# A change to a kernel

A Trainium2 kernel in Tile. Each change is traced through the code before it is run; then its result is given, and at the end why.

## The inputs

From the reference program:

~~~python
D_MODEL = 1024
BATCH = 1
SEQ = 256
DEPTH = 2
N_MIXERS = 2
N_HEADS = 16
HEAD_DIM = D_MODEL // N_HEADS
MOBA_BLOCK = 256
MOBA_TOPK = 3
Q_CHUNK = 64
CONV_WIDTH = 31
D_FF = 2816
N_SUB = 3
N_ATTN = (DEPTH + 1) // 2
N_CONV = DEPTH // 2
EPS = 1e-6
kernel_name = "moba_conformer_conv_hybrid_adaln"
_drawn_inputs = setup_inputs
def setup_inputs(seed: int = 0) -> dict:
    key = jax.random.key(seed)
    ks = jax.random.split(key, 24)
    D = D_MODEL
    nrm = lambda k, shape, fan_in: jax.random.normal(k, shape, jnp.float32) * (fan_in ** -0.5)
    small = lambda k, shape, s: jax.random.normal(k, shape, jnp.float32) * s
    return {
        "x": jax.random.normal(ks[0], (BATCH, SEQ, D), jnp.float32),
        "c": jax.random.normal(ks[1], (BATCH, D), jnp.float32),
        "norm_g": 1.0 + small(ks[2], (DEPTH, N_SUB, D), 0.02),
        "ada_w": nrm(ks[3], (DEPTH, D, N_SUB * 3 * D), D),
        "ada_b": small(ks[4], (DEPTH, N_SUB * 3 * D), 0.02),
        "ffn_w_in": nrm(ks[5], (DEPTH, 2, D, 2 * D_FF), D),
        "ffn_w_out": nrm(ks[6], (DEPTH, 2, D_FF, D), D_FF),
        "attn_w_qkv": nrm(ks[7], (N_ATTN, D, 3 * N_HEADS * HEAD_DIM), D),
        "attn_g_q": 1.0 + small(ks[8], (N_ATTN, HEAD_DIM), 0.02),
        "attn_g_k": 1.0 + small(ks[9], (N_ATTN, HEAD_DIM), 0.02),
        "attn_w_o": nrm(ks[10], (N_ATTN, N_HEADS * HEAD_DIM, D), N_HEADS * HEAD_DIM),
        "conv_w_pw1": nrm(ks[11], (N_CONV, D, 2 * D), D),
        "conv_b_pw1": small(ks[12], (N_CONV, 2 * D), 0.02),
        "conv_w_dw": nrm(ks[13], (N_CONV, CONV_WIDTH, D), CONV_WIDTH),
        "conv_b_dw": small(ks[14], (N_CONV, D), 0.02),
        "conv_ln_g": 1.0 + small(ks[15], (N_CONV, D), 0.02),
        "conv_ln_b": small(ks[16], (N_CONV, D), 0.02),
        "conv_w_pw2": nrm(ks[17], (N_CONV, D, D), D),
        "conv_b_pw2": small(ks[18], (N_CONV, D), 0.02),
    }
def setup_inputs(seed=0):
    import zlib
    import numpy as np
    out = dict(_drawn_inputs(seed))
    spreads = {}
    factors = {'norm_g': 3.196,
     'attn_g_q': 8.0,
     'attn_g_k': 8.0,
     'conv_b_pw1': 8.0,
     'conv_b_dw': 6.927,
     'conv_ln_g': 8.0,
     'conv_ln_b': 8.0,
     'conv_b_pw2': 5.934}
    for name, (base, spread) in spreads.items():
        noise = np.random.default_rng([zlib.crc32(name.encode()), seed]).standard_normal(out[name].shape)
        drawn = base * np.exp(spread * noise) if base else spread * noise
        out[name] = __import__('jax').numpy.asarray(drawn.astype(out[name].dtype))
    for name, factor in factors.items():
        out[name] = (out[name] * factor).astype(out[name].dtype)
    return out
~~~

## The kernel

This version passes the check below. Parts that the changes do not touch are left out, as marked.

~~~python
from contextlib import ExitStack
import concourse.bass as bass
import concourse.tile as tile
from concourse import mybir
from concourse.masks import make_identity
from concourse._compat import with_exitstack
F32 = mybir.dt.float32
F32R = mybir.dt.float32r
AF = mybir.ActivationFunctionType
ALU = mybir.AluOpType
AX = mybir.AxisListType
P = 128
D = 1024
T = 256
KT = D // P
DFF = 2816
NC = DFF // 256
H = 16
CW = 31
EPS = 1e-6
RAW = 6
RING = 6
PUMP = (1.75, 1.8, 1.65, 1.6, 1.6, 1.75)
AHEAD = (1, 2, 1, 1, 1, 1)
PUMP_LOOP = 5
IDLE_START = 20
IDLE_SUMS = 4
IDLE_FIRST = 12
MASKED = 1e30
class Unit:
    def __init__(self, parts, uses=2):
        self.parts, self.uses = parts, uses
        self.hi = self.lo = None
        self.ready = 0
class Vec:
    def __init__(self, layer, sub, kind):
        self.layer, self.sub, self.kind = layer, sub, kind
        self.base = (sub * 3 + kind) * D
        self.acc = self.out = None
        self.phase = 0
class Trunk:
    def __init__(self, ctx, tc, a):
        self.tc, self.nc, self.a = tc, tc.nc, a
        def pool(name, bufs=1, **kw):
            return ctx.enter_context(tc.tile_pool(name=name, bufs=bufs, **kw))
        self.const = pool("const")
        self.rawp = pool("rawp", RAW)
        self.hlp = pool("hlp", RING)
        self.keep = pool("keep")
        self.two = pool("two", 2)
        self.ps = pool("ps", 1, space=bass.MemoryType.PSUM)
        self.vecs = {(l, s, k): Vec(l, s, k) for l in range(2) for s in range(3) for k in range(3)}
# ... lines 53 to 57 left out
    def plan(self):
        a, V = self.a, self.vecs
        stream = []
        def pair_unit(w, c0, n, u):
            nk = 1024 // n
            width = DFF if w.shape[1] == 2 * DFF else D
            rows = w[u * nk * P : (u + 1) * nk * P, :].rearrange("(k p) n -> p k n", p=P)
            view = lambda s: (lambda x: x.rearrange("p (k s n) -> p k s n", s=2, n=n)[:, :, s, :])
            return Unit([([rows[:, :, c : c + n]], view(s)) for s, c in enumerate((c0, c0 + width))])
        def early_unit(w, c0, u):
            rows = w[u * 512 : (u + 1) * 512, :].rearrange("(k p) n -> p k n", p=P)
            return Unit([
                ([rows[:, 2 * s : 2 * s + 2, c : c + 256] for c in (c0, c0 + DFF)], half(s)) for s in range(2)
            ])
        def half(s):
            return lambda x: x[:, s * 1024 : s * 1024 + 1024]
        def col_unit(w, c0, u):
            rows = w[u * 512 : (u + 1) * 512, c0 : c0 + 512].rearrange("(k p) n -> p k n", p=P)
            return Unit([([rows[:, 2 * s : 2 * s + 2, :]], half(s)) for s in range(2)])
        def row_unit(w, j):
            rows = w[j * 256 : (j + 1) * 256, :].rearrange("(k p) n -> p k n", p=P)
            return Unit([([rows[:, s : s + 1, :]], half(s)) for s in range(2)])
        def put(u):
            for s in range(2):
                stream.append(("w", u, s))
        def ada(phase, *keys):
            for key in keys:
                V[key].phase = phase
            return [e for key in keys for half in range(2) for e in ada_half(key, half)]
        def ada_half(key, half):
            return [("a", V[key], 2 * q, 2, half * 512, 512) for q in range(4)]
        def weave(main, entries, start):
            done = 0
            for i, u in enumerate(main):
                put(u)
                if i >= start:
                    want = -(-len(entries) * (i + 1 - start) // (len(main) - 2 - start))
                    stream.extend(entries[done:want])
                    done = want
        def ffn(l, f):
            win, wout = a["ffn_w_in"][l, f], a["ffn_w_out"][l, f]
            return {
                "up": [[pair_unit(win, c * 256, 256, u) for u in range(2)] for c in range(NC)],
                "down": [row_unit(wout, c) for c in range(NC)],
            }
        def ffn_order(p, c0):
            o = []
            for c in range(c0, NC):
                o += p["up"][c] + ([p["down"][c - 1]] if c else [])
            return o + [p["down"][NC - 1]]
        p0 = ffn(0, 0)
# ... lines 109 to 128 left out
        w1, w2 = a["conv_w_pw1"][0], a["conv_w_pw2"][0]
        pw1 = [pair_unit(w1, b * P, P, 0) for b in range(KT)]
        for u in pw1[4:]:
            u.uses = 1
# ... lines 133 to 138 left out
        self.stream = stream
        self.units = [e[1] for e in stream if e[0] == "w" and e[2] == 0]
        self.raws = []
        self.taken = self.split = self.high = 0
    def issue(self):
        if len(self.raws) == len(self.stream):
            return
        e = self.stream[len(self.raws)]
        raw = self.rawp.tile([P, 1024], F32, name="raw", tag="raw")
        if e[0] == "w":
            srcs = e[1].parts[e[2]][0]
        else:
            _, vec, k0, nk, c0, n = e
            w = self.a["ada_w"][vec.layer].rearrange("(p k) n -> p k n", k=KT)
            srcs = [w[:, k0 : k0 + nk, vec.base + c0 : vec.base + c0 + n]]
        m = len(srcs)
        for i, src in enumerate(srcs):
            dst = raw.rearrange("p (k s n) -> p k s n", s=m, n=src.shape[2])[:, :, i, :]
            self.nc.sync.dma_start(dst, src)
        self.raws.append(raw)
    def step(self, eng=None):
        nc = self.nc
        if self.taken == len(self.stream):
            return False
        e, raw = self.stream[self.taken], self.raws[self.taken]
        if e[0] == "w":
            if self.high <= self.taken and not self.high_part(self.taken):
                return False
            u, s = e[1], e[2]
            hi, lo = (u.parts[s][1](x) for x in (u.hi, u.lo))
            raw = self.like(raw, hi)
            (eng or nc.vector).tensor_tensor(lo, raw, hi.bitcast(F32), op=ALU.subtract)
            u.ready += 1
        else:
            if e[1].phase != self.phase:
                return False
            self.ada_fold(raw, *e[1:])
        self.taken += 1
        self.issue()
        self.high = max(self.high, self.taken)
        while self.high < min(self.taken + AHEAD[self.phase], len(self.raws)) and self.high_part(self.high):
            pass
        return True
    def high_part(self, i):
        e = self.stream[i]
        if e[0] == "w":
            u, s = e[1], e[2]
            if s == 0:
                if self.split >= RING and self.units[self.split - RING].uses:
                    return False
                u.hi = self.hlp.tile([P, 2048], F32R, name="whi", tag="whi")
                u.lo = self.hlp.tile([P, 2048], F32R, name="wlo", tag="wlo")
                self.split += 1
            hi = u.parts[s][1](u.hi)
            self.nc.scalar.activation(hi, self.like(self.raws[i], hi), AF.Copy)
        self.high = i + 1
        return True
    @staticmethod
    def like(raw, view):
        return raw if len(view.shape) == 2 else raw.rearrange("p (k n) -> p k n", k=view.shape[1])
    def need(self, unit, part=1):
        while unit.ready <= part:
            if not self.step():
                raise RuntimeError("the ring is too small for this order")
    def block(self):
        self.run_sums()
        self.credit += self.quota
        while self.credit >= 1:
            self.credit -= 1
            if not self.step():
                self.credit = 0
    def take(self, n=None):
        self.quota = PUMP[self.phase] if n is None else n
    def ada_fold(self, raw, vec, k0, nk, c0, n):
        nc = self.nc
        raw = raw.rearrange("p (k n) -> p k n", n=n)
        if k0 == 0:
            if sum(job[1] == self.column_sum for job in self.sums) > 1:
                self.run_sums(True)
            vec.acc = self.fp.tile([P, n], F32, name="acc", tag="acc", bufs=2)
        dst = vec.acc
        for i in range(nk):
            k = k0 + i
            if k == 0:
                nc.vector.tensor_scalar(dst, raw[:, i, :], self.sc[:, k : k + 1], None, op0=ALU.mult)
            else:
                nc.vector.scalar_tensor_tensor(
                    dst, raw[:, i, :], self.sc[:, k : k + 1], dst, op0=ALU.mult, op1=ALU.add
                )
        if vec.kind == 2 and k0 == 4 and c0 == 0:
            vec.out = self.two.tile([P, D], F32, name="gate", tag="gate")
            nc.sync.dma_start(
                vec.out, self.a["ada_b"][vec.layer : vec.layer + 1, vec.base : vec.base + D].to_broadcast([P, D])
            )
        if k0 + nk == KT:
            if vec.kind < 2:
                self.sums.append([3, self.column_sum, vec, dst, c0])
                return
            while any(job[1] == self.row_sum for job in self.sums):
                self.run_sums(True)
            ah = self.fp.tile([P, 512], F32R, name="ah", tag="ah", bufs=1)
            al = self.fp.tile([P, 512], F32R, name="al", tag="al", bufs=1)
            nc.vector.tensor_copy(ah, dst)
            nc.vector.tensor_tensor(al, dst, ah.bitcast(F32), op=ALU.subtract)
            self.sums.append([3, self.row_sum, vec, ah, al, c0])
    def run_sums(self, force=False):
        for job in self.sums:
            job[0] -= 1
        while self.sums and (force or self.sums[0][0] < 0):
            _, f, *args = self.sums.pop(0)
            f(*args)
    def row_sum(self, vec, ah, al, c):
        nc = self.nc
        ps = self.bank("m")
        nc.tensor.matmul(ps, self.ones, ah, start=True, stop=False)
        nc.tensor.matmul(ps, self.ones, al, start=False, stop=True)
        g = vec.out[:, c : c + 512]
        nc.vector.tensor_tensor(g, ps, g, op=ALU.add)
    def column_sum(self, vec, acc, c):
        nc = self.nc
        ps = self.bank("m")
        for i in range(4):
            nc.tensor.matmul(ps[:, i : i + 1], acc[:, i * P : i * P + P], self.one, start=True, stop=True)
        self.finish(vec, ps[:, 0:4], c)
    def finish(self, vec, src, c, n=4):
        nc = self.nc
        if vec.out is None:
            vec.out = self.const.tile([P, KT], F32, name=f"mod{vec.layer}{vec.sub}{vec.kind}")
        k0 = c // P
        o = vec.out[:, k0 : k0 + n]
        r = (vec.sub * 3 + vec.kind) * KT + k0
        nc.vector.tensor_tensor(o, src, self.abT[vec.layer][:, r : r + n], op=ALU.add)
        if vec.kind == 1:
            g = (vec.layer * 3 + vec.sub) * KT + k0
            nc.vector.scalar_tensor_tensor(o, o, 1.0, self.cols[:, g : g + n], op0=ALU.add, op1=ALU.mult)
    def start(self):
        nc, a, const = self.nc, self.a, self.const
        self.mhalf = const.tile([P, KT], F32, name="mhalf")
        nc.vector.memset(self.mhalf, -0.5)
        self.one = const.tile([P, 1], F32, name="one")
        nc.vector.memset(self.one, 1.0)
        warm = const.tile([P, KT], F32, name="warm")
        nc.scalar.activation(warm, self.mhalf, AF.Silu)
        self.sc = const.tile([P, KT], F32, name="sc")
        nc.sync.dma_start(self.sc, a["c"][0].rearrange("(p k) -> p k", k=KT))
        self.x = [self.keep.tile([P, D], F32, name=f"x{t}") for t in range(2)]
        self.hh = self.keep.tile([P, KT, T], F32R, name="hh")
        self.hl = self.keep.tile([P, KT, T], F32R, name="hl")
        rows = [self.fp.tile([n, P], F32, name="rows", tag="sg", bufs=2) for n in (48, 42)]
        ab = [self.fp.tile([72, P], F32, name="ab", tag="g", bufs=3) for l in range(2)]
        nc.scalar.dma_start(rows[0], a["norm_g"].rearrange("l s (k n) -> (l s k) n", n=P))
        nc.scalar.dma_start(ab[0], a["ada_b"][0].rearrange("(k n) -> k n", n=P))
        for i in range(RAW):
            if i == 2:
                nc.sync.dma_start(self.x[0], a["x"][0, 0:P, :])
            if i == 3:
                nc.sync.dma_start(self.x[1], a["x"][0, P:T, :])
            self.issue()
        self.ident = const.tile([P, P], F32, name="ident")
        make_identity(nc, self.ident)
        self.ones = const.tile([P, P], F32R, name="ones")
        nc.vector.memset(self.ones.bitcast(F32), 1.0)
        nc.gpsimd.dma_start(ab[1], a["ada_b"][1].rearrange("(k n) -> k n", n=P))
        r = 0
        self.col = {}
        for name, ap in (
            ("b1", a["conv_b_pw1"].rearrange("o (k n) -> (o k) n", n=P)),
            ("bdw", a["conv_b_dw"].rearrange("o (k n) -> (o k) n", n=P)),
            ("lng", a["conv_ln_g"].rearrange("o (k n) -> (o k) n", n=P)),
            ("lnb", a["conv_ln_b"].rearrange("o (k n) -> (o k) n", n=P)),
            ("gq", a["attn_g_q"]), ("gq", a["attn_g_q"]), ("gk", a["attn_g_k"]), ("gk", a["attn_g_k"]),
        ):
            n, w = ap.shape
            if w == P:
                nc.gpsimd.dma_start(rows[1][r : r + n, :], ap)
                self.col[name] = 48 + r
                r += n
            elif name not in self.col:
                nc.gpsimd.dma_start(rows[1][r : r + 1, 0:64], ap)
                self.col[name] = 48 + r
            else:
                nc.gpsimd.dma_start(rows[1][r : r + 1, 64:P], ap)
                r += 1
        nc.scalar.activation(self.sc, self.sc, AF.Silu)
        self.cols = const.tile([P, 96], F32, name="cols")
        self.abT = [const.tile([P, 72], F32, name=f"abT{l}") for l in range(2)]
        junk = self.bank("y")
        def idle(n):
            for _ in range(n):
                nc.tensor.matmul(junk, self.ones, self.ones.unsqueeze(1).to_broadcast([P, 4, P]), start=True, stop=True)
        idle(IDLE_START)
        pt = self.bank("y")
        nc.tensor.transpose(pt[:, 0:48], rows[0], self.ident[:48, :48])
        nc.tensor.transpose(pt[:, P : P + 72], ab[0], self.ident[:72, :72])
        self.ss[0] = self.two.tile([P, 2], F32, name="ss0", tag="ss0")
        self.ss[1] = self.two.tile([P, 2], F32, name="ss1", tag="ss1")
        up = self.p[0]["up"]
        def constants():
            pt = self.bank("m")
            nc.tensor.transpose(pt[:, 0:42], rows[1], self.ident[:42, :42])
            nc.tensor.transpose(pt[:, P : P + 72], ab[1], self.ident[:72, :72])
            nc.scalar.activation(self.cols[:, 48:90], pt[:, 0:42], AF.Copy)
            nc.scalar.activation(self.abT[1], pt[:, P : P + 72], AF.Copy)
            gq, gk = self.col["gq"], self.col["gk"]
            nc.vector.tensor_scalar(
                self.gqk, self.gqk, self.cols[:, gq : gq + 1], self.cols[:, gk : gk + 1], op0=ALU.mult, op1=ALU.mult
            )
        def need(c, q):
            self.need(up[c][q // 2], q % 2)
        def turn(q, fold):
            fin = self.early_sum(q, *fold, idle)
            ps = self.early_transposes(q)
            if not q:
                idle(IDLE_FIRST)
            if q:
                need(0, q)
                fin()
            else:
                fin()
                need(0, q)
            put = self.early_turn(q, ps)
            need(min(q, 1), q)
            put()
            need(1, q)
        fold = self.early_fold(0)
        nc.vector.tensor_copy(self.cols[:, 0:48], pt[:, 0:48])
        nc.vector.tensor_copy(self.abT[0], pt[:, P : P + 72])
        for t in range(2):
            self.square(t, 0), self.square(t, 1)
        for t in range(2):
            self.rms(t, (0,))
        turn(0, fold)
        def lead(U):
            for q in range(4):
                for c in range(2):
                    U(0, c, q), U(1, c, q)
                    if q == 3:
                        self.block()
                need(2, q)
                if q < 3:
                    fold = self.early_fold(q + 1)
                    if q == 1:
                        self.scaled(0, 1), self.scaled(1, 1)
                    turn(q + 1, fold)
                U(0, 2, q), U(1, 2, q)
            constants()
        return lead
    def early_fold(self, q):
        nc = self.nc
        accs = []
        for e in range(3):
            raw = self.raws[self.taken].rearrange("p (k n) -> p k n", k=4)
            if e != 1:
                acc = self.fp.tile([P, 512], F32, name="acc", tag="acc", bufs=2)[:, 0:256]
                accs.append(acc)
            for i in range(4):
                k = 4 * (e % 2) + i
                if k == 0:
                    nc.vector.tensor_scalar(acc, raw[:, i, :], self.sc[:, k : k + 1], None, op0=ALU.mult)
                else:
                    nc.vector.scalar_tensor_tensor(
                        acc, raw[:, i, :], self.sc[:, k : k + 1], acc, op0=ALU.mult, op1=ALU.add
                    )
            self.taken += 1
            self.issue()
        last = self.raws[self.taken].rearrange("p (k n) -> p k n", k=4)
        self.taken += 1
        self.high = max(self.high, self.taken)
        return accs, last
    def early_sum(self, q, accs, last, idle):
        nc = self.nc
        ps = self.bank("m")
        for j, acc in enumerate(accs):
            if j and not q:
                idle(IDLE_SUMS)
            for i in range(2):
                cs, o = slice(i * P, i * P + P), ps[:, 2 * j + i : 2 * j + i + 1]
                for k in range(4 * j):
                    nc.tensor.matmul(o, last[:, k, cs], self.sc[:, 4 + k : 5 + k], start=k == 0, stop=False)
                nc.tensor.matmul(o, acc[:, cs], self.one, start=j == 0, stop=True)
        self.issue()
        def fin():
            for j, kind in enumerate((1, 0)):
                self.finish(self.vecs[0, 0, kind], ps[:, 2 * j : 2 * j + 2], q * 256, 2)
        return fin
    def early_transposes(self, q):
        ps = self.bank("m")
        for i in range(2):
            for t in range(2):
                c = (q % 2) * 256 + i * P
                o = (2 * i + t) * P
                self.nc.tensor.transpose(ps[:, o : o + P], self.zs[t, q // 2][:, c : c + P], self.ident)
        return ps
    def early_turn(self, q, ps):
        nc = self.nc
        S, B = self.vecs[0, 0, 1].out, self.vecs[0, 0, 0].out
        hf = self.two.tile([P, 4, P], F32, name="hf", tag="hf")
        h = hf.rearrange("p (i t) n -> p i (t n)", i=2)
        hi, lo = (x[:, 2 * q : 2 * q + 2, :] for x in (self.hh, self.hl))
        for i in range(2):
            k = 2 * q + i
            nc.scalar.activation(
                h[:, i, :], ps[:, i * T : i * T + T], AF.Identity, scale=S[:, k : k + 1], bias=B[:, k : k + 1]
            )
        nc.scalar.activation(hi, h, AF.Copy)
        return lambda: nc.vector.tensor_tensor(lo, h, hi.bitcast(F32), op=ALU.subtract)
    def residual(self, t, y, gate, f, last=False):
        nc, x = self.nc, self.x[t]
        if not last:
            self.ss[t] = self.two.tile([P, 2], F32, name=f"ss{t}", tag=f"ss{t}")
        for o, n in ((0, 512), (512, 256), (768, 256)) if last else ((0, 512), (512, 512)):
            s, h = slice(o, o + n), o // 512
            tmp = self.two.tile([P, 512], F32, name="tmp", tag="tmp", bufs=1)[:, 0:n]
            nc.vector.scalar_tensor_tensor(
                tmp, y[h][:, o % 512 : o % 512 + n], f, gate[:, s], op0=ALU.mult, op1=ALU.mult
            )
            nc.vector.tensor_tensor(x[:, s], x[:, s], tmp, op=ALU.add)
            if last:
                nc.sync.dma_start(self.a["out"][0, t * P : (t + 1) * P, s], x[:, s])
            else:
                self.square(t, h)
        if not last:
            self.rms(t)
    def square(self, t, h):
        sq = self.two.tile([P, 512], F32, name="sq", tag="sq", bufs=1)
        self.nc.scalar.activation(
            sq, self.x[t][:, h * 512 : h * 512 + 512], AF.Square, accum_out=self.ss[t][:, h : h + 1]
        )
    def rms(self, t, halves=(0, 1)):
        nc, ss = self.nc, self.ss[t]
        v = self.two.tile([P, 1], F32, name=f"v{t}", tag=f"v{t}")
        r = self.rs[t] = self.two.tile([P, 1], F32, name=f"r{t}", tag=f"r{t}")
        nc.vector.scalar_tensor_tensor(v, ss[:, 0:1], EPS * D, ss[:, 1:2], op0=ALU.add, op1=ALU.add)
        nc.gpsimd.tensor_tensor(r, v, self.mhalf[:, 0:1], op=ALU.pow)
        for h in halves:
            self.scaled(t, h)
    def scaled(self, t, h):
        z = self.zs[t, h] = self.two.tile([P, 512], F32, name="z", tag="z", bufs=3)
        self.nc.vector.tensor_scalar(
            z, self.x[t][:, h * 512 : h * 512 + 512], self.rs[t], float(D) ** 0.5, op0=ALU.mult, op1=ALU.mult
        )
    def turn(self, t, l, s):
        hf = [self.modulate(t, l, s, h) for h in range(2)]
        for h in range(2):
            self.put_h(t, h, hf[h])
    def modulate(self, t, l, s, h):
        nc = self.nc
        S, B = self.vecs[l, s, 1].out, self.vecs[l, s, 0].out
        z = self.zs[t, h]
        ps = self.bank("m")
        for i in range(4):
            nc.tensor.transpose(ps[:, i * P : i * P + P], z[:, i * P : i * P + P], self.ident)
        hf = self.two.tile([P, 4, P], F32, name="hf", tag="hf")
        for i in range(4):
            k = 4 * h + i
            src = ps[:, i * P : i * P + P]
            if h == 0:
                nc.vector.tensor_scalar(hf[:, i, :], src, S[:, k : k + 1], B[:, k : k + 1], op0=ALU.mult, op1=ALU.add)
            else:
                nc.scalar.activation(hf[:, i, :], src, AF.Identity, scale=S[:, k : k + 1], bias=B[:, k : k + 1])
        return hf
    def put_h(self, t, h, hf):
        nc = self.nc
        hi = self.hh[:, 4 * h : 4 * h + 4, t * P : t * P + P]
        lo = self.hl[:, 4 * h : 4 * h + 4, t * P : t * P + P]
        nc.scalar.activation(hi, hf, AF.Copy)
        nc.vector.tensor_tensor(lo, hf, hi.bitcast(F32), op=ALU.subtract)
    def mm3(self, out, lh, ll, rh, rl, start, stop):
        nc = self.nc
        nc.tensor.matmul(out, lh, rh, start=start, stop=False)
        nc.tensor.matmul(out, lh, rl, start=False, stop=False)
        nc.tensor.matmul(out, ll, rh, start=False, stop=stop)
    def cols512(self, ps, t, unit, u):
        self.need(unit)
        self.block()
        ts = slice(t * P, t * P + P)
        for k in range(4):
            kk = 4 * u + k
            cs = slice(k * 512, k * 512 + 512)
            self.mm3(ps, self.hh[:, kk, ts], self.hl[:, kk, ts], unit.hi[:, cs], unit.lo[:, cs], kk == 0, kk == 7)
        unit.uses -= 1
    def rows256(self, y, lh, ll, unit, first, last, mid=None):
        self.need(unit)
        self.block()
        for h in range(2):
            if h and mid:
                mid()
            for k in range(2):
                cs = slice(k * D + h * 512, k * D + h * 512 + 512)
                self.mm3(y[h], lh(k), ll(k), unit.hi[:, cs], unit.lo[:, cs], first and k == 0, last and k == 1)
        unit.uses -= 1
    def bank(self, tag):
        return self.ps.tile([P, 512], F32, name=tag, tag=tag, bufs={"u": 2, "m": 2, "y": 4}[tag])
    def new_y(self):
        return [self.bank("y") for _ in range(2)]
    def ffn(self, i, l, s, before, after, first=None, last=False, mid=None):
        nc, p = self.nc, self.p[i]
# ... lines 536 to 538 left out
        def gate(t, c):
            ps = us.pop((t, c))
            if c not in gs:
                gs[c] = self.fp.tile([P, 2, 256], F32, name="g", tag="g", bufs=3)
            sg = self.fp.tile([P, 256], F32, name="sg", tag="sg", bufs=2)
            nc.scalar.activation(sg, ps[:, 0:256], AF.Silu)
            nc.vector.tensor_tensor(gs[c][:, t, :], ps[:, 256:512], sg, op=ALU.mult)
        def U(t, c, u):
            if u == 0:
                us[t, c] = self.bank("u")
            self.cols512(us[t, c], t, up[c][u], u)
            if u == 1:
                gate(t, c)
        def Uq(t, c, q):
            if q == 0:
                us[t, c] = self.bank("y" if c else "u")
            unit, ts = up[c][q // 2], slice(t * P, t * P + P)
            for k in (2 * q, 2 * q + 1):
                cs = slice(k % 4 * 512, k % 4 * 512 + 512)
                self.mm3(
                    us[t, c], self.hh[:, k, ts], self.hl[:, k, ts], unit.hi[:, cs], unit.lo[:, cs], k == 0, k == 7
                )
            if q % 2:
# ... lines 562 to 564 left out
        def TR(c, ts=(0, 1)):
            ps = self.bank("m")
            g = gs[c]
            for j, t in enumerate(ts):
                for k in range(2):
                    o = (2 * j + k) * P
                    nc.tensor.transpose(ps[:, o : o + P], g[:, t, k * P : k * P + P], self.ident)
            if c not in gts:
                gts[c] = [
                    self.fp.tile([P, 2, 256], F32R, name=n, tag=n, bufs=3) for n in ("gh", "gl")
# ... lines 575 to 577 left out
            src = ps[:, 0 : n * 256].rearrange("p (t n) -> p t n", t=n)
            nc.scalar.activation(hi, src, AF.Copy)
            nc.vector.tensor_tensor(lo, src, hi.bitcast(F32), op=ALU.subtract)
        def Dn(t, c, mid=None):
            if t not in y:
                y[t] = self.new_y()
            hi, lo = gts[c]
            self.rows256(
                y[t], lambda k: hi[:, t, k * P : k * P + P], lambda k: lo[:, t, k * P : k * P + P],
                down[c], c == 0, c == NC - 1, mid,
            )
        if first:
# ... lines 590 to 598 left out
            U(0, 5, 1), U(1, 5, 1), Dn(0, 4), Dn(1, 4)
        else:
            take = self.take
            take(0), U(0, 0, 0), take(1), U(0, 0, 1)
# ... lines 603 to 608 left out
        e = NC - 1
        for c in range(6 if first else 2, e):
            U(0, c, 0), U(1, c, 0), TR(c - 1)
            if c == 7 and mid:
                mid()
            U(0, c, 1), U(1, c, 1)
# ... lines 615 to 617 left out
        self.need(down[e])
        self.run_sums(True)
        Dn(0, e)
        g2 = self.vecs[l, s, 2].out
        self.residual(0, y[0], g2, 0.5, last)
        take(0), U(1, e, 1), take(1), Dn(1, e - 1, lambda: TR(e, (1,)))
        after()
        Dn(1, e)
        self.residual(1, y[1], g2, 0.5, last)
    def attention_constants(self):
        nc = self.nc
        self.gqk = self.const.tile([P, KT], F32, name="gqk")
        for h in range(H):
            r = 64 * (h % 2)
            nc.gpsimd.memset(self.gqk[r : r + 64, h // 2 : h // 2 + 1], -0.125 * 2.0 ** (8.0 * (h + 1) / H))
        self.dist = self.const.tile([P, T], F32, name="dist")
        nc.gpsimd.iota(
            self.dist, pattern=[[-1, T]], base=P, channel_multiplier=1, allow_small_or_imprecise_dtypes=True
        )
        nc.gpsimd.affine_select(
            out=self.dist, in_=self.dist, pattern=[[-1, T]], compare_op=ALU.is_ge, fill=MASKED,
            base=P, channel_multiplier=1,
        )
    def attention(self, ap, before, after):
        nc = self.nc
        us, post, qn, qT, vt, pr, pT, osb, y = {}, {}, {}, {}, {}, {}, {}, {}, {}
        def U(t, units, u):
            if u == 0:
                us[t, id(units)] = self.bank("y")
            self.cols512(us[t, id(units)], t, units[u], u)
        def qk_post(t, g):
            ps = us.pop((t, id(self.qk[g])))
            sq = self.two.tile([P, 512], F32, name="sq", tag="sq", bufs=1)
            nc.scalar.activation(sq, ps, AF.Square)
            s8 = ap.tile([P, 8], F32, name="s8", tag="s8", bufs=2)
            r8 = ap.tile([P, 8], F32, name="r8", tag="r8", bufs=2)
            nc.vector.tensor_reduce(s8, sq.rearrange("p (h d) -> p h d", d=64), axis=AX.X, op=ALU.add)
            nc.vector.tensor_scalar(s8, s8, 1.0 / 64, EPS, op0=ALU.mult, op1=ALU.add)
            nc.gpsimd.tensor_tensor(r8, s8, self.mhalf, op=ALU.pow)
            post[t, g] = ps, r8
        def qk_norm(t, g):
            ps, r8 = post.pop((t, g))
            q = self.two.tile([P, 512], F32, name="z", tag="z", bufs=3)
            nc.vector.tensor_tensor(
                q.rearrange("p (h d) -> p h d", d=64), ps.rearrange("p (h d) -> p h d", d=64),
                r8.unsqueeze(2).to_broadcast([P, 8, 64]), op=ALU.mult,
            )
            qn[t, g] = q
        def qk_turn(t, g):
            q = qn.pop((t, g))
            if g not in qT:
                qT[g] = [ap.tile([P, 2, T], F32, name=n, tag=n, bufs=2) for n in ("qT", "kT")]
            ps = self.bank("m")
            for i in range(4):
                nc.tensor.transpose(ps[:, i * P : i * P + P], q[:, i * P : i * P + P], self.ident)
            pv = ps.rearrange("p (i n) -> p i n", n=P)
            ts = slice(t * P, t * P + P)
            for i in range(2):
                nc.scalar.activation(
                    qT[g][0][:, i, ts], pv[:, i, :], AF.Copy, scale=self.gqk[:, 2 * g + i : 2 * g + i + 1]
                )
            nc.scalar.activation(qT[g][1][:, :, ts], pv[:, 2:4, :], AF.Copy)
        def v_post(t, j):
            if j not in vt:
                vt[j] = ap.tile([P, 2, 512], F32, name="vt", tag="vt", bufs=2)
            nc.scalar.activation(vt[j][:, t, :], us.pop((t, id(self.v[j]))), AF.Copy)
        ranges = ((0, P), (P, 3 * P))
        def scores(pair):
            q, k = qT[pair // 2]
            i = pair % 2
            heads = (2 * pair, 2 * pair + 1)
            ps = {h: self.bank("u") for h in heads}
            for t, (c0, c1) in enumerate(ranges):
                for h in heads:
                    r = 64 * (h % 2)
                    nc.tensor.matmul(
                        ps[h][:, c0:c1], q[r : r + 64, i, t * P : t * P + P], k[r : r + 64, i, 0 : c1 - c0],
                        start=True, stop=True,
                    )
            for h in heads:
                p = ap.tile([P, 3 * P], F32, name="p", tag="p", bufs=3)
                st = ap.tile([P, 4], F32, name="st", tag="st", bufs=4)
                for t, (c0, c1) in enumerate(ranges):
                    nc.vector.tensor_tensor_reduce(
                        out=p[:, c0:c1], in0=ps[h][:, c0:c1], in1=self.dist[:, T - (c1 - c0) :],
                        scale=2.0 ** (-8.0 * (h + 1) / H), scalar=3e38,
                        op0=ALU.add, op1=ALU.min, accum_out=st[:, t : t + 1],
                    )
                for t, (c0, c1) in enumerate(ranges):
                    nc.scalar.activation(
                        p[:, c0:c1], p[:, c0:c1], AF.Exp, bias=st[:, t : t + 1], scale=-1.0,
                        accum_out=st[:, 2 + t : 3 + t],
                    )
                pr[h] = p, st
        def p_norm(pair):
            for h in (2 * pair, 2 * pair + 1):
                p, st = pr[h]
                nc.vector.reciprocal(st[:, 2:4], st[:, 2:4])
                for t, (c0, c1) in enumerate(ranges):
                    nc.vector.tensor_scalar(p[:, c0:c1], p[:, c0:c1], st[:, 2 + t : 3 + t], None, op0=ALU.mult)
        def p_turn(pair):
            for h in (2 * pair, 2 * pair + 1):
                p, _ = pr.pop(h)
                ps = self.bank("m")
                for i in range(3):
                    nc.tensor.transpose(ps[:, i * P : i * P + P], p[:, i * P : i * P + P], self.ident)
                pT[h] = ap.tile([P, 3 * P], F32, name="pT", tag="pT", bufs=4)
                nc.scalar.activation(pT[h], ps[:, 0 : 3 * P], AF.Copy)
        def values(pair):
            ps = self.bank("m")
            heads = (2 * pair, 2 * pair + 1)
            for t, (c0, c1) in enumerate(((0, T), (T, 3 * P))):
                for h in heads:
                    r, c = 64 * (h % 2), (h % 8) * 64
                    nc.tensor.matmul(
                        ps[r : r + 64, t * P : T], vt[h // 8][:, t, c : c + 64], pT[h][:, c0:c1],
                        start=t == 0, stop=t == 1,
# ... lines 735 to 737 left out
            if pair < 4:
                osb[pair] = ap.tile([P, T], F32, name="osb", tag="osb", bufs=4)
                nc.scalar.activation(osb[pair], ps[:, 0:T], AF.Copy)
            else:
                put_o(pair, ps[:, 0:T])
        def put_o(pair, src):
            nc.scalar.activation(self.hh[:, pair, :], src, AF.Copy)
            nc.vector.tensor_tensor(self.hl[:, pair, :], src, self.hh[:, pair, :].bitcast(F32), op=ALU.subtract)
        def O(t, j):
            if t not in y:
                y[t] = self.new_y()
            st = lambda x: (lambda k: x[:, 2 * j + k, t * P : t * P + P])
            self.rows256(y[t], st(self.hh), st(self.hl), self.o[j], j == 0, j == 3)
        S, X, V, Q = scores, p_turn, values, qk_turn
        A, B, C, E = self.qk
        v0, v1 = self.v
        take = self.take
        N, M = qk_norm, p_norm
        R, W, Z = qk_post, v_post, put_o
# ... lines 757 to 774 left out
        self.need(self.o[3])
        self.run_sums(True)
        O(0, 3)
        gate = self.vecs[0, 1, 2].out
# ... lines 779 to 781 left out
    def taps(self):
        nc = self.nc
        wdw = self.a["conv_w_dw"][0]
        self.w2 = self.const.tile([P, 8, 32], F32, name="w2")
        tq = [self.fp.tile([P, P], F32, name=f"tq{i}") for i in range(2)]
        for i in range(2):
            nc.gpsimd.memset(tq[i], 0.0)
            for q in range(4):
                r = 16 * i + 4 * q
                n = min(4, CW - r)
                nc.gpsimd.dma_start(
                    tq[i][32 * q : 32 * q + 32, 0 : n * 32].rearrange("b (j c) -> b j c", c=32),
                    wdw[r : r + n, :].rearrange("j (b c) -> b j c", c=32),
                )
        def fin():
            ps = self.bank("m")
            for i in range(2):
                nc.tensor.transpose(ps[:, i * P : i * P + P], tq[i], self.ident)
            nc.scalar.activation(self.w2.rearrange("p q b -> p (q b)"), ps[:, 0 : 2 * P], AF.Copy)
        return fin
    def conv(self, cp, before, after):
        nc, a = self.nc, self.a
# ... lines 804 to 806 left out
        mask = cp.tile([P, 32], F32, name="mask")
        nc.gpsimd.tensor_tensor(mask, self.ident[:, 0:32], self.ident[:, 32:64], op=ALU.add)
        for i in range(2, 4):
            nc.gpsimd.tensor_tensor(mask, mask, self.ident[:, 32 * i : 32 * i + 32], op=ALU.add)
        ub = [cp.tile([P, 288], F32, name=f"ub{i}") for i in range(3)]
        for u in ub:
            nc.gpsimd.memset(u[:, 0:30], 0.0)
            nc.gpsimd.memset(u[:, 286:288], 0.0)
        us, R, wd, cs, yv, st, mv, rs = {}, {}, {}, {}, {}, {}, {}, {}
        def wide(b):
            wd[b] = cp.tile([P, 8, 4, 32], F32, name="wd", tag="wd", bufs=2)
            nc.gpsimd.tensor_tensor(
                wd[b], self.w2[:, :, 4 * b : 4 * b + 4].unsqueeze(3).to_broadcast([P, 8, 4, 32]),
                mask.unsqueeze(1).unsqueeze(1).to_broadcast([P, 8, 4, 32]), op=ALU.mult,
            )
        def U(b):
            unit = self.pw1[b]
            self.need(unit)
            self.block()
            us[b] = self.bank("u")
            for s in range(2):
                out = us[b][:, s * T : s * T + T]
                for k in range(KT):
                    cs = slice(k * 256 + s * P, k * 256 + s * P + P)
                    self.mm3(out, unit.hi[:, cs], unit.lo[:, cs], self.hh[:, k, :], self.hl[:, k, :], k == 0, k == KT - 1)
            unit.uses -= 1
        def UT(ps, b, t):
            unit = self.pw1[b]
            self.need(unit)
            self.block()
            ts = slice(t * P, t * P + P)
            for k in range(KT):
                cs = slice(k * 256, k * 256 + 256)
                self.mm3(ps, self.hh[:, k, ts], self.hl[:, k, ts], unit.hi[:, cs], unit.lo[:, cs], k == 0, k == KT - 1)
            unit.uses -= 1
        def evac(ps):
            e = self.two.tile([P, 512], F32, name="z", tag="z", bufs=3)
            nc.scalar.activation(e, ps, AF.Copy)
            return e
        def across(b, t, e, c):
            if b not in us:
                us[b] = self.bank("u")
            for s in range(2):
                nc.tensor.transpose(
                    us[b][:, s * T + t * P : s * T + t * P + P], e[:, c + s * P : c + s * P + P], self.ident
                )
        def glu(b):
            ps = us.pop(b)
            u = ub[b % 3]
            sg = cp.tile([P, T], F32, name="sg", tag="sg", bufs=2)
            nc.scalar.activation(sg, ps[:, T:], AF.Sigmoid, bias=cols[:, b1 + 8 + b : b1 + 9 + b])
            nc.vector.scalar_tensor_tensor(
                u[:, 30:286], ps[:, 0:T], cols[:, b1 + b : b1 + b + 1], sg, op0=ALU.add, op1=ALU.mult
            )
        def spread(b):
            u = ub[b % 3]
            R[b] = cp.tile([P, 4, 284], F32, name="R", tag="R", bufs=2)
            for g in range(4):
                for j in range(4):
                    dst, src = R[b][32 * j : 32 * j + 32, g, :], u[32 * g : 32 * g + 32, j : j + 284]
                    if 4 * g + j in (1, 4, 7, 10, 13):
                        nc.scalar.activation(dst, src, AF.Copy)
                    else:
                        nc.vector.tensor_copy(dst, src)
        def C(b, t0=0, n=T):
            if b not in cs:
                cs[b] = self.bank("m")
                us["v", b] = cp.tile([P, T], F32, name="v", tag="v", bufs=2)
# ... lines 875 to 884 left out
        def VT(b, ts=(0, 1)):
            v = us["v", b]
            h, i = b // 4, b % 4
            for t in ts:
                if i == 0:
                    yv[t, h] = self.bank("y")
                nc.tensor.transpose(yv[t, h][:, i * P : i * P + P], v[:, t * P : t * P + P], self.ident)
            if i == 3:
                for t in ts:
                    if h == 0:
                        st[t] = cp.tile([P, 2, 6], F32, name=f"st{t}")
                    nc.vector.bn_stats(st[t][:, h, :], yv[t, h])
        def moments(t):
            mv[t] = cp.tile([P, 2], F32, name=f"mv{t}")
            rs[t] = cp.tile([P, 1], F32, name=f"lr{t}")
            nc.vector.bn_aggr(mv[t], st[t])
            nc.vector.tensor_scalar(rs[t], mv[t][:, 1:2], EPS, None, op0=ALU.add)
            nc.gpsimd.tensor_tensor(rs[t], rs[t], self.mhalf[:, 0:1], op=ALU.pow)
        def norm(t, h):
            z = self.two.tile([P, 512], F32, name="z", tag="z", bufs=3)
            nc.vector.tensor_scalar(z, yv[t, h], mv[t][:, 0:1], rs[t], op0=ALU.subtract, op1=ALU.mult)
            self.zs[t, h] = z
        def swish(t, h):
# ... lines 908 to 911 left out
            hf = self.two.tile([P, 4, P], F32, name="hf", tag="hf")
# ... lines 913 to 919 left out
        def put(t, h):
            hf = self.zs[t, h]
            for i in (0, 2):
                k = 4 * h + i
                hi = self.hh[:, k : k + 2, t * P : t * P + P]
                lo = self.hl[:, k : k + 2, t * P : t * P + P]
                nc.vector.tensor_copy(hi, hf[:, i : i + 2, :])
                nc.vector.tensor_tensor(lo, hf[:, i : i + 2, :], hi.bitcast(F32), op=ALU.subtract)
        y = {}
        def O(t, j):
            if t not in y:
                y[t] = self.new_y()
            st_ = lambda x: (lambda k: x[:, 2 * j + k, t * P : t * P + P])
            self.rows256(y[t], st_(self.hh), st_(self.hl), self.pw2[j], j == 0, j == 3)
        gate = self.vecs[1, 1, 2].out
        warm = cp.tile([P, KT], F32, name="warm")
        b2 = cp.tile([P, D], F32, name="b2")
# ... lines 937 to 997 left out
    def run(self):
        tc = self.tc
        def turn(t, l, s):
            return lambda: self.turn(t, l, s)
        with tc.tile_pool(name="f0", bufs=1) as self.fp:
            self.attention_constants()
            self.ffn(0, 0, 0, None, turn(0, 0, 1), self.start())
        with tc.tile_pool(name="at", bufs=1) as ap:
            self.fp, self.phase = ap, 1
            self.attention(ap, turn(1, 0, 1), turn(0, 0, 2))
        with tc.tile_pool(name="f1", bufs=1) as self.fp:
            self.ffn(1, 0, 2, turn(1, 0, 2), turn(0, 1, 0))
            self.ffn(2, 1, 0, turn(1, 1, 0), turn(0, 1, 1), mid=self.taps())
        with tc.tile_pool(name="cv", bufs=1) as cp:
            self.fp, self.phase = cp, 4
            self.conv(cp, turn(1, 1, 1), turn(0, 1, 2))
        with tc.tile_pool(name="f3", bufs=1) as self.fp:
            self.ffn(3, 1, 2, turn(1, 1, 2), lambda: None, last=True)
@with_exitstack
def trunk(ctx: ExitStack, tc: tile.TileContext, ins, out):
    a = dict(ins, out=out)
    t = Trunk(ctx, tc, a)
    ctx.enter_context(tc.manual_schedule())
    t.run()
_INS = [
# ... lines 1023 to 1026 left out
def kernel(**inputs):
# ... lines 1028 to 1032 left out
    for name in _INS:
        v = _np.ascontiguousarray(inputs[name])
        arrays[f"in_{name}_dram"] = v
        aps[name] = nc.dram_tensor(f"in_{name}_dram", v.shape, mybir.dt.from_np(v.dtype), kind="ExternalInput").ap()
    out = nc.dram_tensor("out_0_dram", (1, T, D), F32, kind="ExternalOutput").ap()
# ... lines 1038 to 1042 left out
~~~

## The check

Each version is built for the chip and then run in the instruction-level simulator with its race detector on. The run must end, and the outputs must be finite and agree with the reference within bounds. A version can fail by a data race, a semaphore race, a deadlock, NaN or inf, wrong values, a read of memory that it has not written, or a refusal by the build. The simulator fills memory that was never written with NaN and refuses most reads of bytes that still belong to an earlier tile. Tile gives a tile its slot at its first write; tiles of one tag take their slots in the order in which the code first writes them, while other ready work may be reordered; a deadlock over slots is found when the kernel is built.

## Change 1, to the kernel above

~~~diff
--- before.py
+++ after.py
@@ -289,9 +289,9 @@
         nc.scalar.dma_start(rows[0], a["norm_g"].rearrange("l s (k n) -> (l s k) n", n=P))
         nc.scalar.dma_start(ab[0], a["ada_b"][0].rearrange("(k n) -> k n", n=P))
         for i in range(RAW):
+            if i == 1:
+                nc.sync.dma_start(self.x[0], a["x"][0, 0:P, :])
             if i == 2:
-                nc.sync.dma_start(self.x[0], a["x"][0, 0:P, :])
-            if i == 3:
                 nc.sync.dma_start(self.x[1], a["x"][0, P:T, :])
             self.issue()
         self.ident = const.tile([P, P], F32, name="ident")
@@ -320,6 +320,12 @@
                 nc.gpsimd.dma_start(rows[1][r : r + 1, 64:P], ap)
                 r += 1
         nc.scalar.activation(self.sc, self.sc, AF.Silu)
+        self.sc32 = self.fp.tile([P, KT, 32], F32, name="sc32")
+        nc.gpsimd.tensor_copy(self.sc32, self.sc.unsqueeze(2).to_broadcast([P, KT, 32]))
+        self.pick = const.tile([P, 1], F32, name="pick")
+        nc.vector.tensor_reduce(
+            self.pick, self.ident.rearrange("p (k c) -> p k c", c=32)[:, :, 0], axis=AX.X, op=ALU.add
+        )
         self.cols = const.tile([P, 96], F32, name="cols")
         self.abT = [const.tile([P, 72], F32, name=f"abT{l}") for l in range(2)]
         junk = self.bank("y")
@@ -346,8 +352,11 @@
         def need(c, q):
             self.need(up[c][q // 2], q % 2)
         def turn(q, fold):
+            if not q:
+                ps = self.early_transposes(q)
             fin = self.early_sum(q, *fold, idle)
-            ps = self.early_transposes(q)
+            if q:
+                ps = self.early_transposes(q)
             if not q:
                 idle(IDLE_FIRST)
             if q:
@@ -385,38 +394,48 @@
         return lead
     def early_fold(self, q):
         nc = self.nc
-        accs = []
-        for e in range(3):
+        acc = self.fp.tile([P, 512], F32, name="acc", tag="acc", bufs=2)[:, 0:256]
+        shift = []
+        for e in range(4):
             raw = self.raws[self.taken].rearrange("p (k n) -> p k n", k=4)
-            if e != 1:
-                acc = self.fp.tile([P, 512], F32, name="acc", tag="acc", bufs=2)[:, 0:256]
-                accs.append(acc)
+            self.taken += 1
+            self.high = max(self.high, self.taken)
+            if e >= 2:
+                shift.append(raw)
+                continue
             for i in range(4):
-                k = 4 * (e % 2) + i
+                k = 4 * e + i
                 if k == 0:
                     nc.vector.tensor_scalar(acc, raw[:, i, :], self.sc[:, k : k + 1], None, op0=ALU.mult)
                 else:
                     nc.vector.scalar_tensor_tensor(
                         acc, raw[:, i, :], self.sc[:, k : k + 1], acc, op0=ALU.mult, op1=ALU.add
                     )
-            self.taken += 1
             self.issue()
-        last = self.raws[self.taken].rearrange("p (k n) -> p k n", k=4)
-        self.taken += 1
-        self.high = max(self.high, self.taken)
-        return accs, last
-    def early_sum(self, q, accs, last, idle):
-        nc = self.nc
+        return acc, shift
+    def early_sum(self, q, acc, shift, idle):
+        nc = self.nc
+        rows = self.bank("m")
         ps = self.bank("m")
-        for j, acc in enumerate(accs):
-            if j and not q:
+        for i in range(2):
+            if not q:
+                nc.tensor.matmul(ps[:, i : i + 1], acc[:, i * P : i * P + P], self.one, start=True, stop=True)
+        for e, raw in enumerate(shift):
+            if not q:
                 idle(IDLE_SUMS)
-            for i in range(2):
-                cs, o = slice(i * P, i * P + P), ps[:, 2 * j + i : 2 * j + i + 1]
-                for k in range(4 * j):
-                    nc.tensor.matmul(o, last[:, k, cs], self.sc[:, 4 + k : 5 + k], start=k == 0, stop=False)
-                nc.tensor.matmul(o, acc[:, cs], self.one, start=j == 0, stop=True)
-        self.issue()
+            for k in range(4):
+                nc.tensor.matmul(
+                    rows[32 * k : 32 * k + 32, 0:256], self.sc32[:, 4 * e + k, :], raw[:, k, :],
+                    start=e == 0, stop=e == 1,
+                )
+            self.issue()
+        br = self.two.tile([P, 256], F32, name="br", tag="sq", bufs=1)
+        nc.scalar.activation(br, rows[:, 0:256], AF.Copy)
+        for i in range(2):
+            if q:
+                nc.tensor.matmul(ps[:, i : i + 1], acc[:, i * P : i * P + P], self.one, start=True, stop=True)
+        for i in range(2):
+            nc.tensor.matmul(ps[:, 2 + i : 3 + i], br[:, i * P : i * P + P], self.pick, start=True, stop=True)
         def fin():
             for j, kind in enumerate((1, 0)):
                 self.finish(self.vecs[0, 0, kind], ps[:, 2 * j : 2 * j + 2], q * 256, 2)
~~~

### Trace

1. The diff, hunk by hunk.
 - `start`, DMA order: the loads of `self.x[0]` and `self.x[1]` each move one place earlier among the `raw` loads on the sync queue.
 - `start`, constants: new `sc32` `[P, 8, 32]` in pool `f0`, written by GpSimd. New `pick` `[P, 1]` in `const`, written by VectorE from `ident`.
 - `turn`: for q = 0 `early_transposes` (tag "m") moves ahead of `early_sum`. For q > 0 the order stays.
 - `early_fold`: one `acc` instead of two. The two shift pieces are kept as raw views, and only two `issue()` calls remain.
 - `early_sum`: two "m" banks, `rows` and `ps`. Four matmuls per piece go to 32-partition strips of `rows`, each piece followed by an `issue()` call, then come `br` (tag "sq") and `pick` matmuls.

2. x loads. Does anything read x before its DMA? Both tiles come from `keep` and have their own storage, so the move only changes arrival order.

3. `sc32`. The copy follows `nc.scalar.activation(self.sc, self.sc, AF.Silu)` in the code, so it reads the silu values across engines under a tracked dependency. Source and destination are SBUF, legal for GpSimd. Its size is 8·32·4 = 1024 bytes per partition in `f0`, and one `acc` name is dropped while its tag keeps bufs=2. Growth is small. The view `self.sc32[:, 4 * e + k, :]` is `[128, 32]`, a stationary operand with 32 columns.

4. `pick`. `ident` viewed `p (k c)` with c = 32 and column 0 taken gives `[P, 4]`. Row p has a one only at columns 0, 32, 64, 96, so the sum is 1 for p in {0, 32, 64, 96} and 0 elsewhere. `make_identity` is traced earlier and writes all of `ident`. The output is `[P, 1]` fp32, matching the reduced shape.

5. Arithmetic of the shift. The stationary operand has 32 equal columns sc[:, 4e+k], the moving one is `raw[:, k, :]` `[128, 256]`, and the output is `rows[32k : 32k+32, 0:256]`. For k = 0 the strip is 0:32, for k = 3 it is 96:128, all quadrant starts. Within a strip e = 0 starts and e = 1 stops. Does the start for k = 1 clear the bits of k = 0? The Trainium skill's PSUM page says that the cleared region is the bank times the quadrants written, so the strips are independent. All 128 partitions are written before `br` reads `rows[:, 0:256]`. Multiplying `br` by `pick` adds partitions 0, 32, 64, 96, i.e. k = 0..3 over both pieces: the full sum over 8 values of k. The values are right.

6. Columns of `ps`. Columns 0 and 1 come from `acc` with `self.one`, and columns 2 and 3 from `br` with `self.pick`. Each is a single start/stop matmul, so clearing bits harms no open group. `fin` reads `ps[:, 0:2]` for kind 1 and `ps[:, 2:4]` for kind 0, as the fold order gives (pieces 0, 1 scale; 2, 3 shift, matching the former `k = 4 * (e % 2) + i`).

7. Raw ring. RAW = 6. At `early_fold(0)` len(raws) = 6 and taken = 0. Pieces 0 and 1 are folded and issue raws 6 and 7. Pieces 2 and 3 are only collected; taken ends at 4 and len at 8. In `early_sum` each `issue()` follows the four matmuls reading its piece, giving len 10. `raws[self.taken]` always exists. Raw 8 reuses piece 2's slot, whose last readers are already traced. This closes.

8. `br` uses tag "sq", bufs=1, at 1024 of 2048 bytes. At q = 0 the previous owner is a `square` output with no reader after its write. At q = 0 the squares are traced before `turn(0, fold)`, so the slot is free in time.

9. PSUM tag "m" at q > 0. `bank` gives "m" bufs=2. The first writes are: `rows` (strip matmuls), then `ps` (the `if q` matmuls after the `br` activation), then the transposes. With slots A and B, `rows` takes A, `ps` takes B, and the transposes wait for A. `rows`' last reader is the `br` activation, which waits for nothing later. The transposes then get A. This order runs through.

10. PSUM tag "m" at q = 0. Does the same hold with the transposes moved ahead? In code order:
 - `ps = self.early_transposes(q)` writes an "m" tile X: slot A.
 - in `early_sum`, `rows = self.bank("m")` and `ps = self.bank("m")` write nothing yet. Slots go at first write.
 - `if not q: nc.tensor.matmul(ps[:, i : i + 1], acc...)` writes `ps`: slot B.
 - `nc.tensor.matmul(rows[32 * k : ...` with e = 0, k = 0 is the first write to `rows`: a third "m" tile with both slots taken.

11. When does A come free? X is read by `early_turn`: `nc.scalar.activation(h[:, i, :], ps[...], AF.Identity, scale=S[...], bias=B[...])`. Columns 0 and 1 of B, `self.vecs[0, 0, 0].out`, are written by `finish` for kind 0 inside `fin()`, reading `ps[:, 2:4]`. Those columns come from the `pick` matmuls on `br`, and `br` comes from `rows[:, 0:256]`. So A's release needs `rows` to have been written.

12. When does B come free? Its last writers are the `pick` matmuls and its last reader is the kind 0 `finish`. Both depend on `br`, hence on `rows`. So B's release needs `rows` as well.

13. Is there an escape by reordering? Letting `rows` go before X or `ps` would break the cycle, but tiles of one tag are first written in code order: X, `ps`, `rows`. Could another tag supply the bank? `idle` writes `junk` from tag "y", and `rows` is explicitly "m"; 2 + 2 + 4 banks already fill all 8. The old code at q = 0 held only two "m" tiles (sum and transposes), which fitted.

14. Partly omitted `ffn` and `__init__` do not bear on this: `turn(0, fold)` runs inside `start()` before `lead` is returned, and the bufs figure is printed in `bank`.

15. Weighing. The new operands are legal, the sums are right and the raw ring is consistent. The one fault is certain on every schedule: at q = 0 three "m" tiles must be live together with two slots, and each holder is released only after the third is written and read. The forecast is a slot deadlock, found when the kernel is built, at the first matmul into `rows`.

Verdict before the run: it deadlocks (chance of passing: 3 in 100).

### Result

The version deadlocked.

~~~text
DeadlockException: Deadlock detected!
Tile m_225 (needed by I-233, InstMatmult from kernel.py::427) is waiting for a slot of tag 'm' (without tag= or offset=, a tile's tag is its name) of pool 'ps' (bufs=2); all of that tag's slots are held by m_220, m_226.
Tile raw_237 (needed by I-238, InstDMACopy from kernel.py::157) is waiting for a slot of tag 'raw' (without tag= or offset=, a tile's tag is its name) of pool 'rawp' (bufs=6); all of that tag's slots are held by raw_124, raw_126, raw_128, raw_131, raw_189, raw_196.
If the tiles on a line above must be live at the same time, raise bufs= for their tag or give some of them another tag.
[cut]
~~~

## Trying a fix

Steps 10 to 13 found it: m_225 is `rows`; holders m_220 and m_226 are the q = 0 transposes and `ps`. raw_237's line follows from the blocked strip matmuls. Tag "y" has four slots, so q = 0 transposes can use it, keeping both early moves.

~~~diff
--- before.py
+++ after.py
@@ -442,5 +442,5 @@
         return fin
     def early_transposes(self, q):
-        ps = self.bank("m")
+        ps = self.bank("m" if q else "y")
         for i in range(2):
             for t in range(2):
~~~

At q = 0 tag "m" now holds only `ps` and `rows`. Tag "y" holds `junk`, `pt` and the transposes, three of four slots. The later `Uq` tiles for c = 1 and c = 2 need all four, but the last `idle`, the copies of `pt` and `early_turn` free the earlier ones without waiting for them. For q > 0 step 9 stands. No PSUM bank is added. The remaining risk is a hidden fault in the strip matmuls or left-out lines. Chance of passing: 87 in 100.

The patched version passed the check.

The build ended and every compared value agreed, so the slot cycle is gone; the patched version was not run on a chip. The patch cures the fault and keeps the early transposes and the early `self.one` matmuls. It gives up one "y" slot until `early_turn` has read it. Moving `rows` to "y" at q = 0 is another place by the printed code. That `lead` receives `Uq` is a guess at left-out lines.

## Why change 1 failed

A tile gets its slot at its first write, and tiles of one tag are first written in code order. That rule comes from the check's description; the counts come from the code. Before the change, q = 0 needed only two "m" tiles, the sum bank and the transposes, which `bufs` covered. For q > 0, `rows` frees its slot at the `br` copy, before the transposes need one.

On a chip. The build stops while the instructions are being ordered, so no program exists and nothing reaches a chip.

The trace in hindsight. Steps 10 to 12 decided it, and they hold: each holder's release depends on the tile that waits. Step 13 holds on the order of first writes. Its count of all 8 banks is of slots set aside by tag, not of slots in use: the patched version takes the q = 0 transposes from "y" with no bank added. Step 7's raw count, length 8 before the two `issue()` calls in `early_sum`, agrees with six held raws and a ninth waiting. The failed build did not settle steps 5 and 6, on the strips and the columns of `ps`, but the patched version keeps those lines and passed. Step 14 notes left-out lines without resting on them.

To carry over. When a change adds a tile to a tag, moves a tile's first write earlier or moves a last use later, list the tiles of that tag in first-write order and check that, at each new one beyond `bufs`, some holder's last use does not wait for it.
